# A change to a kernel

A Trainium2 kernel in raw Bass. Each change is traced through the code before it is run; then its result is given, and at the end why.

## The inputs

From the reference program:

~~~python
D_MODEL = 1024
BATCH = 1
SEQ = 256
DEPTH = 2
GRID_W = 64
CTX_LEN = 256
HEAD_DIM = 64
ATTN_HEADS = 8
KV_HEADS = 2
Q_PER_KV = ATTN_HEADS // KV_HEADS
ATTN_WIDTH = ATTN_HEADS * HEAD_DIM
KV_WIDTH = KV_HEADS * HEAD_DIM
WINDOW = 128
BLOCK = 128
FOURIER_GROUPS = 4
FOURIER_GROUP_DIM = 64
FOURIER_WIDTH = FOURIER_GROUPS * FOURIER_GROUP_DIM
CONV_GROUPS = 4
CONV_WIDTH = 256
CONV_TAPS = 3
MIX_WIDTH = ATTN_WIDTH + FOURIER_WIDTH + CONV_WIDTH
PROJ_SIZES = (ATTN_WIDTH, KV_WIDTH, KV_WIDTH, ATTN_WIDTH,
              FOURIER_WIDTH, FOURIER_WIDTH,
              CONV_WIDTH, CONV_WIDTH, CONV_WIDTH, CONV_WIDTH)
PROJ_WIDTH = 2 * ATTN_WIDTH + 2 * KV_WIDTH + 2 * FOURIER_WIDTH + 4 * CONV_WIDTH
ROPE_FREQS = HEAD_DIM // 4
ROPE_BASE = 10000.0
NORM_EPS = 1e-6
N_EVEN = (DEPTH + 1) // 2
N_ODD = DEPTH // 2
N_MOD = 9
D_FF = 2816
EPS = 1e-6
DA_HEADS = 4
DA_HD = 64
DA_VD = 2 * DA_HD
ML_HEADS = 4
ML_QK = 64
ML_V = 128
ML_CONV = 3
GLA_HEADS = 4
GLA_K = 128
CHUNK = 64
def setup_inputs(seed=0):
    out = dict(first_inputs(seed))
    for name, value in second_inputs(seed + 1).items():
        if name != "x":
            out[name + "_2"] = value
    return out
def setup_inputs(seed=0):
    import zlib
    import numpy as np
    out = dict(_drawn_inputs(seed))
    spreads = {}
    factors = {'b_mod': 3.092,
     'sink': 21.561,
     'conv_b': 8.0,
     'mlstm_conv_b_2': 3.831,
     'mlstm_norm_g_2': 3.322}
    for name, (base, spread) in spreads.items():
        noise = np.random.default_rng([zlib.crc32(name.encode()), seed]).standard_normal(out[name].shape)
        drawn = base * np.exp(spread * noise) if base else spread * noise
        out[name] = jnp.asarray(drawn.astype(out[name].dtype))
    for name, factor in factors.items():
        out[name] = (out[name] * factor).astype(out[name].dtype)
    return out
~~~

## The kernel

This version passes the check below. Parts that the changes do not touch are left out, as marked.

~~~python
import math
from contextlib import ExitStack
import numpy as np
import concourse.bass as bass
from concourse import mybir
F32 = mybir.dt.float32
U32 = mybir.dt.uint32
F32R = mybir.dt.float32r
ALU = mybir.AluOpType
ACT = mybir.ActivationFunctionType
AX = mybir.AxisListType
P = 128
D = 1024
KC = D // P
SEQ = 256
CTX = 256
NT = SEQ + CTX
TT = NT // P
# ... lines 19 to 31 left out
GLA_HEADS = 4
CHUNK = 64
LAM_INIT = 0.8 - 0.6 * math.exp(-0.3 * 0)
GLA_TAU = 16.0
STAGE = 2
RING = 4
DEEP = 4
LEAD = 3
# ... lines 40 to 96 left out
        self.kind, self.rises, self.kw, self.start = kind, rises, kw, {}
    def at(self, name, k=0):
        return self.start.get(name, 0) + k
# ... lines 100 to 114 left out
def plan():
    ph = []
    def add(kind, rises, **kw):
        ph.append(Phase(kind, rises, **kw))
# ... lines 119 to 125 left out
    def gemm(w, col0, n, evac, tok=(0, NT), src="h", ks=(KC,), row0=0, fed=True, peel=False, sumsq=None, hper=0, order=tuple(range(KC)), rises=None, **kw):
        per = 2 if evac == "tok" else len(ks)
        r = gemm_rises(n, per, evac, fed, sumsq, (tok[1] - tok[0]) // SEQ)
        for name, count in (rises or {}).items():
            r[name] = r.get(name, 0) + count
        host = None
        if hper:
            host, hosted = take(hper * (n // 4))
            r.update(hosted)
        add("gemm", r, hper=hper, host=host, order=order, w=w, col0=col0, n=n, evac=evac, tok=tok, src=src, ks=ks,
            per=per, step=2 if evac == "tok" else 4, row0=row0, fed=fed, peel=peel or not fed or sumsq == "resid", sumsq=sumsq, **kw)
# ... lines 137 to 159 left out
    for l in range(DEPTH):
        both = l < DEPTH - 1
# ... lines 162 to 175 left out
        else:
            gemm(("w_in", l), 0, 4, "copy", tok=(0, nt), dst=0, extra="post_c",
                 rises={"rstd_ready": 1, "added": 4, "presq": 3, "pre_added": 2})
            gemm(("w_in", l), 768, 4, "copy", tok=(0, nt), dst=6, extra="sum_c", rises={"presq": 1, "ms_sum": 1, "rms_ready": 1, "diag_ready": 1})
            gemm(("w_in", l), 1280, 4, "copy", tok=(0, nt), dst=10, extra="pre_c", norm=(1, 0), first=0, done=(0, 0, 0),
                 rises={"rstd_ready": 1, "t_ready": 8, "hi_ready": 6, "h_ready": 4})
            add("gates", {"gates_done": 1}, nt=nt)
            gemm(("w_in", l), 1792, 4, "copy", tok=(0, nt), dst=14, extra="pre_c", norm=(1, 0), first=4, done=(8, 6, 4),
                 rises={"hi_ready": 2, "h_ready": 4})
# ... lines 185 to 194 left out
        if both:
            gemm(("w_out", l), 0, 4, "post", tok=(0, nt), dst=0, l=l, sumsq="y", hper=4, order=OUT_ORDER, clear=True, adds=4,
                 rises={"sq_used": 4, "sums_clear": 1})
# ... lines 198 to 200 left out
        else:
            gemm(("w_out", l), 0, 4, "post", tok=(0, nt), dst=0, l=l, sumsq="y", hper=2, order=OUT_ORDER, clear=True, adds=4, extra="sum_ctx2", norm=(2, 0), first=-3, done=(0, 0, 0),
                 rises={"sq_used": 4, "sums_clear": 1, "ms_sum": 1, "rms_ready": 1, "diag_ready": 1, "rstd_ready": 1, "presq": 4, "pre_added": 2, "t_ready": 2})
# ... lines 204 to 206 left out
    for l in range(DEPTH):
        last = l == DEPTH - 1
        if l:
            modvec(1, l, (0, 1, 2))
        def ffn(i, nt, hpers):
            w = ("ffn_w_in_2", l, i)
            if (l, i) == (0, 0):
                add("head", {"unit_done": 4, "w_hi": 4, "w_ready": 4, "c_done": 2, **{f"bank_free{b}": 1 for b in range(4)}, "ms_sum": 2, "rms_ready": 2,
# ... lines 215 to 218 left out
            for half in range(2):
                if (l, i, half) == (0, 0, 0):
                    gemm(w, 2 * P, 2 * FH - 4, "swiglu", tok=(0, nt), dst=2, hper=hpers[0])
                    modvec(1, 0, (0,), (1,))
                else:
                    gemm(w, half * FH * P, 2 * FH, "swiglu", tok=(0, nt), dst=0, hper=hpers[2 * half])
                gemm(("ffn_w_out_2", l, i), 0, KC, "resid", tok=(0, nt), src="g", ks=(6, 5), row0=half * FH, l=l, g=2 * i,
                     sumsq="resid" if half else None, fed=not (last and i and half), peel=i and half, hper=hpers[2 * half + 1])
# ... lines 227 to 233 left out
        if l == 0:
            gemm(w, 0, 8, "copy", dst=0, hper=2)
            add("rotary", {"roped2": 1, "lam_e": 1}, half=0)
            gemm(w, 1024, 2, "tok", dst="vda")
            add("rotary", {"roped2": 1}, half=1)
            gemm(w, 1536, 4, "copy", dst=8, hper=2)
            add("presplit", {"small_hi": 1, "small_lo": 1, "lam_ready": 1}, l=l)
            gemm(w, 2048, 2, "tok", dst="vm")
            add("rows", {"gate_rows": 1, "gate_bias": 1, "gate_ln": 1, "rows_ready": 1})
            gemm(w, 2560, 4, "copy", dst=12, fed=False, hper=2)
# ... lines 244 to 248 left out
            gemm(("even_w_out_2", 0), 0, 8, "resid", l=l, g=1, sumsq="resid")
        else:
            add("presplit", {"small_hi": 1, "small_lo": 1}, l=l)
            gemm(w, 0, 4, "copy", tok=(0, SEQ), dst=0)
            add("decay_gates", {"lr_done": 1, "lr_sb": 1, "z_done": 8, "z_sb": 8})
# ... lines 254 to 263 stand in the diff
    norm("final", SEQ)
    add("store", {"out_T": 4, "out_sb": 4})
    total = {}
    for p in ph:
        p.start = dict(total)
        for k, v in p.rises.items():
            total[k] = total.get(k, 0) + v
    return ph, total
def build_program(nc, t, const, out):
    phases, total = plan()
    seen = {}
    with ExitStack() as stack:
        def sb(name, shape, dt=F32):
            return stack.enter_context(nc.sbuf_tensor(name, shape, dt))
        sizes = {"resid": KC * NT, "big": 24 * NT, "hT": KC * NT, "mixT": KC * NT, "vtok": TT * D + TT * ML_HEADS, "stage": STAGE * KC * P,
                 "scr": 2 * RING * KC * P, "modw": 2 * KC * SEG,
# ... lines 280 to 286 left out
        def over(name, base, at, shape, dt=F32):
            return nc.alloc_sbuf_tensor_at(name, shape, dt, offset=base_of[base] + 4 * at)
        resid = over("resid", "resid", 0, [P, KC, NT])
        big = over("big", "big", 0, [P, 24 * NT])
        big3 = big[:, :].rearrange("p (c n) -> p c n", n=NT)
        vtok = over("vtok", "vtok", 0, [P, TT, D])
        vda = over("vda", "vtok", 0, [P, TT, 4, P])
        vm = over("vm", "vtok", TT * 4 * P, [P, TT, 4, P + 1])
        hT = over("hT", "hT", 0, [P, KC, NT])
        mixT = over("mixT", "mixT", 0, [P, KC, NT])
        stage = over("stage", "stage", 0, [P, STAGE, KC, P])
        scr = over("scr", "scr", 0, [P, 2 * RING * KC * P])
        modw = over("modw", "modw", 0, [P, 2, KC, SEG])
        deep = over("deep", "modw", 0, [P, DEEP, KC, P])
        wgate_p = [over(f"wgate_{n}", "big", (20 + 2 * i) * NT, [P, KC, P], F32R) for i, n in enumerate(("hi", "lo"))]
        wlr_p = [over(f"wlr_{n}", at, 0, [P, KC, 64], F32R) for n, at in (("hi", "wfbd"), ("lo", "svec"))]
        h_hi = over("h_hi", "hT", 0, [P, KC, NT], F32R)
        h_lo = over("h_lo", "mixT", 0, [P, KC, NT], F32R)
        g_hi = over("g_hi", "big", 0, [P, 12, NT], F32R)
        g_lo = over("g_lo", "big", 12 * NT, [P, 12, NT], F32R)
        w_hi = over("w_hi", "scr", 0, [P, RING, KC, P], F32R)
        w_lo = over("w_lo", "scr", 4096, [P, RING, KC, P], F32R)
# ... lines 309 to 318 left out
        ps = stack.enter_context(nc.psum_tensor("ps", [P, 8, BANK], F32))
        epsc = sb("epsc", [P, 1])
# ... lines 321 to 335 left out
        small = sb("small", [P, 256])
# ... lines 337 to 341 left out
        def S(name):
            if name not in sems:
                sems[name] = stack.enter_context(nc.semaphore(name))
            return sems[name]
        def up(ins, name, times=1, by=1):
            seen[name] = seen.get(name, 0) + times * by
            return ins.then_inc(S(name), by)
# ... lines 349 to 358 left out
        ident = C("ident")
# ... lines 360 to 383 left out
        def turns(eng, n, step, peel=False):
# ... lines 385 to 418 left out
        def sp_setup(eng, p):
            vectors(eng, rows1, ROWS1)
            eng.dma_start(ident, const[:, 0:P]).then_inc(S("rows_in"), 16)
# ... lines 422 to 453 left out
        def sp_segment(eng, p, i, per_turn, x):
# ... lines 455 to 464 left out
            eng.dma_start(modb[0:2, par, :], b[l:l + 1, cols].broadcast_to([2, SEG])).then_inc(mod_full[par], 16)
# ... lines 466 to 475 left out
        def sp_four(eng, p, w, cols, segments=False):
# ... lines 477 to 492 left out
        def sp_gemm(eng, p):
            k = p.kw
            w, ks, u0, per, step = weight(k["w"]), k["ks"], p.at("unit_done"), k["per"], k["step"]
# ... lines 496 to 498 left out
            for i, js, _ in turns(eng, k["n"], step):
                for j in js:
                    for s in range(per):
                        u = u0 + j * per + s
                        slot, full, _, again = arrival(u)
                        if u >= STAGE:
                            eng.wait_ge(S("w_ready"), i * (step * per) + (u - again + 1))
# ... lines 506 to 518 left out
        def sp_store(eng, p):
            for tile in range(2):
                for half in range(2):
                    eng.wait_ge(S("out_sb"), 2 * tile + half + 1)
                    eng.dma_start(out[tile * P:(tile + 1) * P, half * 512:half * 512 + 512],
                                  vtok[:, tile, half * 512:half * 512 + 512]).then_inc(S("out_written"), 16)
            eng.wait_ge(S("out_written"), 64)
        mm, tr = nc.tensor.matmul, nc.tensor.transpose
# ... lines 527 to 590 left out
        def pe_post_sums(eng, p, v, used, ready, k):
            eng.wait_ge(S("sq_used"), used)
            pe_half_sums(v, [sqsum[:, v * SEQ:(v + 1) * SEQ]], True, False)
            eng.wait_ge(S("sq_ready"), ready)
# ... lines 595 to 672 left out
        def pe_gemm(eng, p):
            k = p.kw
            a, b = k["tok"]
            ks, u0, per, step, evac = k["ks"], p.at("unit_done"), k["per"], k["step"], k["evac"]
# ... lines 677 to 679 left out
            def weights(i, u):
                eng.wait_ge(S("w_ready"), i * (step * per) + (u + 1))
# ... lines 682 to 812 left out
        def act_cross(eng, p):
            l, u0, used = p.kw["l"], p.at("unit_done"), p.at("sq_used")
            def keep(half, k):
                cols = slice(half * SEQ, (half + 1) * SEQ)
                eng.wait_ge(S("unit_done"), u0 + k + 1) if half else eng.wait_ge(S("x_done"), p.at("x_done", k + 1))
# ... lines 818 to 847 left out
        def act_head(eng, p):
# ... lines 849 to 858 left out
            def gate(half, q):
                cols, bank = slice(half * SEQ, (half + 1) * SEQ), 2 * q + 1 - half
                eng.wait_ge(S("c_done"), p.at("c_done", q + 1)) if half else eng.wait_ge(S("unit_done"), u0 + 2 * q + 2)
# ... lines 862 to 884 left out
        def act_split(eng, u, i=0, turn=0, rounds=1):
            slot, full, arrived, _ = arrival(u, i, turn)
            eng.wait_ge(full, arrived)
            if u >= RING:
                eng.wait_ge(S("unit_done"), i * turn + (u - RING + 1))
            up(act(w_hi[:, u % RING], slot, ACT.Copy), "w_hi", rounds)
        def act_feed(eng, p, units=range(LEAD)):
            for s in units:
                act_split(eng, p.at("unit_done") + s)
        def act_high(p, c, x, nt, **kw):
            up(act(h_hi[:, c, 0:nt], x, ACT.Copy, **kw), "hi_ready")
        def act_presplit(eng, p):
# ... lines 897 to 899 left out
            eng.wait_ge(S("unit_done"), p.at("unit_done"))
            if p.kw["l"] == 0:
                eng.wait_ge(S("roped2"), p.at("roped2"))
                eng.wait_ge(S("lam_e"), p.at("lam_e"))
                up(act(small[:, 162:164], small[:, 160:162], ACT.Exp), "lam_ready")
            up(act(parts[0][:, :, :], w[:, :, :], ACT.Copy), "small_hi")
        def act_gemm(eng, p):
            k = p.kw
            a, b = k["tok"]
            n = b - a
            u0, per, step, evac = p.at("unit_done"), k["per"], k["step"], k["evac"]
            turn = per * step
            if p.at("decayed"):
                eng.wait_ge(S("decayed"), p.at("decayed"))
            for i, js, rounds in turns(eng, k["n"], step, peel=k["peel"]):
                for j in js:
                    for x in splits(p, i, j, rounds):
                        if rounds > 1:
# ... lines 918 to 925 stand in the diff
                        act(small[:, 212:213], epsc[:, :], ACT.Sqrt)
                    if evac == "swiglu" and j % 2 == 0:
                        eng.wait_ge(S("unit_done"), i * turn + (u0 + j + 1))
                        eng.wait_ge(S(f"bank_free{j + 1}"), p.at(f"bank_free{j + 1}") + i)
                        up(act(sg[:, j // 2, 0:n], ps[:, j, 0:n], ACT.Silu), f"bank_free{j}", rounds)
                    elif evac == "tok":
                        eng.wait_ge(S("unit_done"), i * turn + (u0 + 2 * j + 2))
                        up(act(tok_dst(k, i, j, 0), tok_out(j, 0), ACT.Copy), f"bank_free{2 * j}", rounds)
                    elif evac == "copy" and j % 2 and not k["sumsq"]:
                        eng.wait_ge(S("unit_done"), i * turn + (u0 + j + 1))
                        up(act(gemm_dst(k, i, j, n), ps[:, j, 0:n], ACT.Copy), f"bank_free{j}", rounds)
                    if evac == "post":
                        eng.wait_ge(S("unit_done"), u0 + j + 1)
                        act_square(eng, p, ps[:, j, 0:n], i, j, rounds)
                        for v in range(n // SEQ):
                            last = act_post_half(eng, p, k["l"], j, k["dst"] + j, v)
                        up(last, f"bank_free{j}")
                    elif k["sumsq"] and i * step + j == k["n"] - 1:
                        act(small[:, 212:213], epsc[:, :], ACT.Sqrt)
# ... lines 945 to 951 left out
                    elif k["sumsq"]:
# ... lines 953 to 959 left out
        def tok_dst(k, i, j, half):
            tiles = slice(2 * half, 2 * half + 2)
            if k["dst"] == "vtok":
                return vtok[:, tiles, bass.ds(i * (2 * SEQ) + (k["dst0"] + j) * SEQ, SEQ)].rearrange("p a (g n) -> p a g n", n=P)
            return {"vda": vda, "vm": vm}[k["dst"]][:, tiles, 2 * j:2 * j + 2, 0:P]
        def gemm_dst(k, i, j, n):
            return big[:, bass.ds(i * (4 * NT) + (k["dst"] + j) * NT, n)]
        def act_store(eng, p):
            for g in (1, 3):
                eng.wait_ge(S("out_T"), g + 1)
                eng.wait_ge(S("out_sb"), g)
                up(act(vtok[:, g // 2, (g % 2) * 512:(g % 2) * 512 + 512], ps[:, g, :], ACT.Copy), "out_sb")
        V = nc.vector
        def link(ins):
            chain["dve"] += 1
            ins.then_inc(S("dve_chain"), 1)
            nc.vector.wait_ge(S("dve_chain"), chain["dve"])
        def dve_setup(eng, p):
            for z in (svec[:, :, :, :], wfbd[:, :, :], modb[:, :, :], wgate[:, :, :], gateb[:, :], wlr[:, :, :]):
                V.memset(z, 0.0).then_inc(S("zeroed"), 1)
            V.memset(epsc[:, :], EPS).then_inc(S("eps_set"), 1)
# ... lines 981 to 1086 left out
        def dve_pre_half(eng, p, v, m, n, after_first=None):
# ... lines 1088 to 1115 left out
        def dve_head(eng, p):
# ... lines 1117 to 1128 left out
            def gated(half, q):
                cols, bank, n = slice(half * SEQ, (half + 1) * SEQ), 2 * q + 1 - half, 2 * (1 - half) + q + 1
                eng.wait_ge(S("sg_half"), p.at("sg_half", n))
                if half == 0:
                    eng.wait_ge(S("unit_done"), u0 + 2 * q + 2)
# ... lines 1134 to 1172 left out
        def dve_split(eng, u, i=0, turn=0, rounds=1):
            eng.wait_ge(S("w_hi"), i * turn + (u + 1))
            up(V.tensor_tensor(w_lo[:, u % RING], arrival(u)[0], w_hi[:, u % RING].bitcast(F32), ALU.subtract), "w_ready", rounds)
        def dve_feed(eng, p, units=range(LEAD)):
            for s in units:
                dve_split(eng, p.at("unit_done") + s)
# ... lines 1179 to 1185 left out
        def dve_gemm(eng, p):
            k = p.kw
            a, b = k["tok"]
            n = b - a
            u0, per, step, evac = p.at("unit_done"), k["per"], k["step"], k["evac"]
            turn = per * step
            def evacuate(i, j, rounds):
                if evac == "post" or evac in ("copy", "swiglu") and (j % 2) != (evac == "swiglu"):
                    return
                eng.wait_ge(S("unit_done"), i * turn + (u0 + j * per + per))
                if evac == "swiglu":
# ... lines 1197 to 1199 left out
                    cols = bass.ds(i * (2 * NT) + (k["dst"] + j // 2) * NT, n)
# ... lines 1201 to 1205 left out
                elif evac == "resid":
                    gate = modA[2 + k["l"]][:, :, :, :].rearrange("p s c v -> p (s c v)")
                    for v in range(n // SEQ):
# ... lines 1209 to 1213 left out
                        if k["sumsq"] and i * step + j == k["n"] - 1 and (v + 1) * SEQ < n:
                            up(last, "half_evac")
                    up(last, f"bank_free{j}", rounds)
                elif evac == "tok":
# ... lines 1218 to 1220 left out
            for i, js, rounds in turns(eng, k["n"], step, peel=k["peel"]):
                for j in js:
# ... lines 1223 to 1225 left out
                    for x in splits(p, i, j, rounds):
                        if rounds > 1:
                            dve_split(eng, u0 + x, i, turn, rounds)
                        else:
                            dve_split(eng, u0 + i * turn + x)
# ... lines 1231 to 1236 stand in the diff
                        dve_extra(eng, p, j)
        def pool_sums(eng, p, n, items, step):
            if p.at("ms_sum"):
                eng.wait_ge(S("ms_sum"), p.at("ms_sum"))
            up(nc.gpsimd.memset(sqsum[:, :], 0.0), "sums_clear")
            eng.wait_ge(S("sums_clear"), p.at("sums_clear", 1))
            for i, js, rounds in turns(eng, items - 1, step):
                for j in js:
                    eng.wait_ge(S("sq_ready"), i * step + (p.at("sq_ready") + j + 1))
                    if p.at("sq_used") + j:
                        eng.wait_ge(S("sq_used"), i * step + (p.at("sq_used") + j))
# ... lines 1248 to 1251 left out
        def pool_add_square(eng, p, cols, slot, ready, used):
            eng.wait_ge(S("sq_ready"), ready)
# ... lines 1254 to 1262 left out
        def pool_cross(eng, p):
            ready, used = p.at("sq_ready"), p.at("sq_used")
            for k in range(3):
                pool_add_square(eng, p, slice(0, SEQ), k % 2, ready + k + 1, used + k)
            pool_add_square(eng, p, slice(SEQ, NT), 0, ready + 5, used + 3)
            pool_pairs(eng, p)
            for k in (1, 2):
                pool_add_square(eng, p, slice(SEQ, NT), k % 2, ready + 5 + k, used + 3 + k)
        def pool_head(eng, p):
            pool_pairs(eng, p)
        def pool_gemm(eng, p):
            k = p.kw
            if k["evac"] == "post":
                n = k["tok"][1] - k["tok"][0]
                if k.get("extra") == "sum_ctx2":
                    pool_pairs(eng, p)
                if k["clear"]:
                    eng.wait_ge(S("unit_done"), p.at("unit_done", 1))
# ... lines 1281 to 1287 left out
            elif p.kw["sumsq"]:
                eng.wait_ge(S("unit_done"), p.at("unit_done", 1))
# ... lines 1290 to 1301 left out
        def conv3(x, y, taps, w, bias, sets, done=None):
# ... lines 1303 to 1307 left out
            ins = G.tensor_tensor(y[:, :, 0:SEQ - 1], y[:, :, 0:SEQ - 1], tap2[:, :, 1:SEQ], ALU.add)
# ... lines 1309 to 1405 left out
        def act_mix1(eng, p):
# ... lines 1407 to 1423 left out
            def exps(n):
# ... lines 1425 to 1428 left out
                up(act(probs[:, n % 4, 0:kt * P], ps[:, n % 4, 0:kt * P], ACT.Exp, bias=nm[:, n:n + 1], scale=HD ** -0.5,
                       accum_out=rsum[:, n:n + 1]), "probs_raw")
# ... lines 1431 to 1552 left out
        ssq = small[:, 168:200]
# ... lines 1554 to 1680 left out
        def act_even(eng, p):
            evacuated(eng, p)
            def exps(i):
# ... lines 1684 to 1687 left out
                for c in range(2):
                    n = 2 * i + c
                    b = 2 * (i % 3) + c
                    up(act(probs2[:, b, 0:kt * P], ps[:, b, 0:kt * P], ACT.Exp, bias=nm[:, n:n + 1], scale=HD ** -0.5,
                           accum_out=rsum[:, n:n + 1]), "probs_raw")
# ... lines 1693 to 1722 left out
            def square_mem(h):
                eng.wait_ge(S("mem_done"), p.at("mem_done", 2 * h + 2))
                for tile in range(TT):
# ... lines 1726 to 1728 left out
                    act(junk, mtok[:, tile, h, :], ACT.Square, accum_out=ssq[:, 16 + 4 * tile + h:17 + 4 * tile + h]).then_inc(S("act_chain"), 1)
# ... lines 1730 to 1792 left out
        def dve_even(eng, p):
# ... lines 1794 to 1863 left out
            for j in range(8):
# ... lines 1865 to 1869 left out
                if j == 2:
                    dve_feed(eng, p, (0, 1))
                if j == 5:
                    dve_feed(eng, p, (2,))
            eng.wait_ge(S("roots"), p.at("roots", 1))
            up(V.reciprocal(ssq[:, 0:16], ssq[:, 0:16]), "rstds")
            memory(7)
            eng.wait_ge(S("roots"), p.at("roots", 2))
            up(V.reciprocal(ssq[:, 16:32], ssq[:, 16:32]), "rstds")
            eng.wait_ge(S("rstds"), p.at("rstds", 2))
            rs = ssq[:, 16:32].rearrange("p (t h) -> p t h", h=4)
            for h in range(ML_HEADS):
                m = mtok[:, :, h, :]
                up(V.tensor_tensor(m, m, rs[:, :, h].unsqueeze(2).broadcast_to([P, TT, P]), ALU.mult), "mem_normed")
            for h in range(DA_HEADS):
                eng.wait_ge(S("hi_ready"), p.at("hi_ready", h + 1))
                up(V.scalar_tensor_tensor(h_lo[:, h, :], ps[:, h, :], small[:, 165:166], h_hi[:, h, :].bitcast(F32), ALU.mult, ALU.subtract), "h_ready")
            eng.wait_ge(S("osig"), p.at("osig", 1))
            for h in range(ML_HEADS):
                eng.wait_ge(S("mem_T"), p.at("mem_T", h + 1))
                up(V.scalar_tensor_tensor(mixT[:, 4 + h, :], ps[:, 4 + h, :], cols2[:, ML_G + h:ML_G + h + 1], big3[:, 12 + h, :], ALU.mult, ALU.mult),
# ... lines 1891 to 1894 left out
        def pool_even(eng, p):
            evacuated(eng, p)
            up(G.memset(vm[:, :, :, P:P + 1], 1.0), "ones_set")
            for c in range(4):
                w = [cols2[:, MCONV_W + tap * 4 + c:MCONV_W + tap * 4 + c + 1] for tap in range(3)]
                conv3(big3[:, 8 + c, :], big3[:, 16 + c, :], (convt[:, 0, :], convt[:, 1, :]), w, cols2[:, MCONV_B + c:MCONV_B + c + 1], 2,
                      "conv_lin" if c == 3 else None)
            eng.wait_ge(S("rstds"), p.at("rstds", 1))
# ... lines 1903 to 1914 stand in the diff
        bend, blast, eblast = small[:, 0:8], small[:, 32:64], small[:, 64:96]
        STREAMS = [(d, h) for d in range(2) for h in range(GLA_HEADS)]
        def pe_decay_gates(eng, p):
            for name in ("bank_free4", "bank_free5", "bank_free6", "bank_free7", "mod_sum0", "mod_sum1", "mod_kept"):
# ... lines 1919 to 1921 left out
            for i, (d, h) in enumerate(STREAMS):
                if i >= 4:
                    eng.wait_ge(S("z_sb"), p.at("z_sb", i - 3))
                r = slice(32 * d, 32 * d + 16)
                up(mm(ps[:, 4 + i % 4, :], wgla[r, h * P:h * P + P], lrT[r, :], start=True, stop=True), "z_done")
# ... lines 1927 to 1933 stand in the diff
                    last = tr(ps[:, i % 4, a * P:a * P + P], ckd[:, i, a * P:a * P + P], ident)
                up(last, "ckd_T")
            for i, (d, h) in enumerate(STREAMS):
                eng.wait_ge(S("ckd_sb"), p.at("ckd_sb", i + 1))
                if i >= 4:
                    eng.wait_ge(S("st_sb"), p.at("st_sb", i - 3))
                for a in range(2):
                    last = mm(ps[:, 4 + i % 4, 0:SEQ], ckdT[:, i, a * P:a * P + P], vtok[:, 2 + a, h * SEQ:h * SEQ + SEQ], start=a == 0, stop=a == 1)
                up(last, "st_done")
            for i, (d, h) in enumerate(STREAMS):
# ... lines 1944 to 1951 stand in the diff
                              start=True, stop=True)
                up(last, "a_done")
            eng.wait_ge(S("xkd_sb"), p.at("xkd_sb", 8))
            eng.wait_ge(S("a_sb"), p.at("a_sb", 8))
            for i, (d, h) in enumerate(STREAMS):
# ... lines 1957 to 1977 stand in the diff
                    for a in range(2):
                        last = tr(ps[:, 4 + h, half * SEQ + a * P:half * SEQ + a * P + P], otok[:, a, h, half * P:half * P + P], ident)
                up(last, "o_T")
        def act_decay_gates(eng, p):
            eng.wait_ge(S("lr_done"), p.at("lr_done", 1))
            up(act(lrT, ps[0:64, 4, :], ACT.Copy), "lr_sb")
        def act_decays(eng, p, j):
            if p.kw["decays"] == "k" and j == 0:
                eng.wait_ge(S("z_sb"), p.at("z_sb"))
                for d in range(2):
                    alink(act(softplus[d], gates_of(d), ACT.Abs))
            if p.kw["decays"] == "k" and j in (1, 2):
                alink(act(softplus[j - 1], softplus[j - 1], ACT.Exp, scale=-1.0))
            if p.kw["decays"] == "k" and j == 3:
# ... lines 1992 to 2026 stand in the diff
        def dve_decay_gates(eng, p):
            for i in range(8):
                eng.wait_ge(S("z_done"), p.at("z_done", i + 1))
                up(V.tensor_scalar(big3[:, 16 + i, :], ps[:, 4 + i % 4, :], cols2[:, GLA_B + i:GLA_B + i + 1], None, ALU.add), "z_sb")
        def dve_decays(eng, p, j):
            d = p.kw["decays"]
            eng.wait_ge(S("la_ln"), p.at("la_ln"))
            for h in (2 * j, 2 * j + 1):
                i = 4 * d + h
                z = big3[:, 16 + i, :].rearrange("p (s n) -> p s n", s=2)
                link(V.scalar_tensor_tensor(z, z, 0.0, softplus[d][:, 2 * h:2 * h + 2, :], ALU.min, ALU.subtract))
                back = slice(None, None, -1) if d else slice(None)
                bc, bx = big3[:, 16 + i, SEQ:NT], big3[:, 16 + i, 0:SEQ]
                V.tensor_tensor_scan(bc[:, back], ones[:, 0:SEQ], bc[:, back], 0.0, ALU.mult, ALU.add)
                link(V.tensor_tensor_scan(bx[:, back], restart[:, d, :][:, back], bx[:, back], 0.0, ALU.mult, ALU.add))
                end = bc[:, 0:1] if d else bc[:, SEQ - 1:SEQ]
# ... lines 2043 to 2086 stand in the diff
                up(V.scalar_tensor_tensor(mixT[:, c, 0:SEQ], ps[:, 4 + c // 2, c % 2 * SEQ:c % 2 * SEQ + SEQ], cols2[:, GLA_G + c % 2:GLA_G + c % 2 + 1],
                                          big3[:, 8 + c, 0:SEQ], ALU.mult, ALU.mult), "o_gated")
                if c:
                    dve_low(eng, p, c - 1, c - 1, SEQ)
            dve_low(eng, p, KC - 1, KC - 1, SEQ)
        def pool_odd(eng, p):
            evacuated(eng, p)
            up(G.memset(amask, 0.0), "masked")
# ... lines 2095 to 2099 left out
        def _(eng):
            run(eng, {"cross": pool_cross, "head": pool_head, "squares": pool_squares, "gemm": pool_gemm, "mix1": pool_mix1, "even": pool_even, "odd": pool_odd})
        @block.sync
        def _(eng):
            run(eng, {"setup": sp_setup, "mask": sp_mask, "cross": sp_cross, "head": sp_head, "mod": sp_mod, "gemm": sp_gemm, "store": sp_store})
        @block.tensor
        def _(eng):
            run(eng, {"setup": pe_setup, "cross": pe_cross, "head": pe_head, "constants": pe_constants, "load": pe_load, "mod": pe_mod, "norm": pe_norm, "gemm": pe_gemm,
                      "mix1": pe_mix1, "rows": pe_rows_of_gates, "decay_gates": pe_decay_gates, "even": pe_even, "odd": pe_odd, "store": pe_store})
        @block.scalar
        def _(eng):
            run(eng, {"setup": act_setup, "cross": act_cross, "head": act_head, "load": act_load, "squares": act_squares, "feed": act_feed, "presplit": act_presplit, "gates": act_gates, "rows": act_rows_of_gates, "decay_gates": act_decay_gates, "norm": act_norm, "gemm": act_gemm,
                      "mix1": act_mix1, "even": act_even, "odd": act_odd, "store": act_store})
        @block.vector
        def _(eng):
            run(eng, {"setup": dve_setup, "cross": dve_cross, "head": dve_head, "constants": dve_constants, "load": dve_load, "feed": dve_feed, "presplit": dve_presplit, "rotary": dve_rotary, "rows": dve_rows_of_gates, "decay_gates": dve_decay_gates, "mod": dve_mod, "modvec": dve_modvec, "norm": dve_norm,
                      "gemm": dve_gemm, "mix1": dve_mix1, "even": dve_even, "odd": dve_odd, "store": dve_store})
    for name, n in total.items():
        assert seen.get(name, 0) == n, (name, seen.get(name, 0), n)
# ... lines 2119 to 2159 left out
~~~

## The check

Each version is built for the chip and then run in the instruction-level simulator with its race detector on. The run must end, and the outputs must be finite and agree with the reference within bounds. A version can fail by a data race, a semaphore race, a deadlock, NaN or inf, wrong values, a read of memory that it has not written, or a refusal by the build. The simulator fills memory that was never written with NaN and refuses most reads of bytes that still belong to an earlier tile.

## Change 1, to the kernel above

~~~diff
--- before.py
+++ after.py
@@ -254,10 +254,11 @@
             gemm(w, 512, 4, "copy", dst=4, decays="k", rises={"la_ln": 1})
             gemm(w, 1024, 2, "tok", dst="vtok", dst0=0, decays=0, rises={"la_ln": 1, "decayed": 4})
             gemm(w, 1536, 2, "tok", dst="vtok", dst0=2, decays=1, rises={"decayed": 4})
-            gemm(w, 2048, 8, "copy", tok=(0, SEQ), dst=8, fed=False)
-            add("odd", {"cums": 8, "c_exp": 8, "ckd": 8, "ckd_T": 8, "ckd_sb": 8, "st_done": 8, "st_sb": 8, "masked": 1,
-                        "x_exp": 8, "e_exp": 1, "x_in": 8, "xkd_T": 8, "xkd_sb": 8, "a_done": 8, "a_sb": 8,
-                        "u_done": 24, "u_sb": 24, "o_done": 4, "r_silu": 1, "o_sq": 8, "o_roots": 1, "o_normed": 4, "o_T": 4,
+            gemm(w, 2048, 8, "copy", tok=(0, SEQ), dst=8, fed=False, decays="x",
+                 rises={"c_exp": 8, "k_exp": 8, "cums": 8, "x_exp": 7, "q_exp": 7, "ckd": 7, "k_in": 7})
+            add("odd", {"x_exp": 1, "q_exp": 1, "ckd": 1, "k_in": 1, "ckd_T": 8, "ckd_sb": 8, "st_done": 8, "st_sb": 8, "masked": 1,
+                        "e_exp": 1, "x_in": 8, "q_in": 8, "xkd_T": 8, "xkd_sb": 8, "a_done": 8, "a_sb": 8,
+                        "u_done": 24, "u_sb": 24, "o_done": 8, "r_silu": 1, "o_sq": 8, "o_roots": 1, "o_normed": 4, "o_T": 4,
                         "o_gated": 8, **out_rises}, l=l)
             gemm(("odd_w_out_2", 0), 0, 8, "resid", tok=(0, SEQ), l=l, g=1, sumsq="resid")
         ffn(1, SEQ if last else NT, (0, 0, 0, 0) if last else (2, 4, 2, 0))
@@ -918,8 +919,10 @@
                             act_split(eng, u0 + x, i, turn, rounds)
                         else:
                             act_split(eng, u0 + i * turn + x)
-                    if "decays" in k:
+                    if k.get("decays") in ("k", 0, 1):
                         act_decays(eng, p, j)
+                    if k.get("decays") == "x":
+                        act_stream(eng, p, i * step + j)
                     if k.get("extra") == "sum_ctx2" and j == 0:
                         for q in range(4):
                             act_pair_square(eng, p, 1, q)
@@ -1231,6 +1234,8 @@
                     evacuate(i, j, rounds)
                     if k.get("decays") in (0, 1):
                         dve_decays(eng, p, j)
+                    if k.get("decays") == "x":
+                        dve_stream(eng, p, i * step + j)
                     if seg is not None:
                         dve_cols(eng, p, i, k["hper"], seg, rounds)
                     if "extra" in k:
@@ -1903,12 +1908,11 @@
             rs = ssq[:, 0:16].rearrange("p (t h) -> p t h", h=4)
             up(G.tensor_tensor(atok, atok, rs.unsqueeze(3).broadcast_to([P, TT, 4, P]), ALU.mult), "att_normed")
         lrT = diag[0:64, :]
-        ckd = scr[:, 512:2560].rearrange("p (i n) -> p i n", n=SEQ)
-        ckdT = scr[:, 2560:4608].rearrange("p (i n) -> p i n", n=SEQ)
-        state = scr[:, 4608:6656].rearrange("p (i n) -> p i n", n=SEQ)
+        ckd = big3[:, 16:24, SEQ:NT]
+        ckdT = scr[:, 3072:5120].rearrange("p (i n) -> p i n", n=SEQ)
+        state = big3[:, 16:24, SEQ:NT]
         amask = big3[:, 8:16, SEQ:NT]
         otok = big[:, 16 * NT:20 * NT].rearrange("p (a h e) -> p a h e", a=2, h=GLA_HEADS)
-        ojunk = big[:, 20 * NT:20 * NT + SEQ]
         softplus = [big3[:, 8:16, SEQ:NT], big3[:, 8:16, 0:SEQ]]
         def gates_of(d):
             return big3[:, 16 + 4 * d:20 + 4 * d, :].rearrange("p c (s n) -> p (c s) n", s=2)
@@ -1927,7 +1931,7 @@
         def pe_odd(eng, p):
             evacuated(eng, p)
             for i, (d, h) in enumerate(STREAMS):
-                eng.wait_ge(S("ckd"), p.at("ckd", i + 1))
+                eng.wait_ge(S("ckd"), p.at("ckd", i - 6))
                 if i >= 4:
                     eng.wait_ge(S("ckd_sb"), p.at("ckd_sb", i - 3))
                 for a in range(2):
@@ -1944,8 +1948,9 @@
                 eng.wait_ge(S("x_in"), p.at("x_in", i + 1))
                 eng.wait_ge(S("xkd_sb"), p.at("xkd_sb", i - 3)) if i >= 4 else eng.wait_ge(S("ckd_sb"), p.at("ckd_sb", 8))
                 for a in range(2):
-                    last = tr(ps[:, i % 4, a * P:a * P + P], hT[:, i, a * P:a * P + P], ident)
+                    last = tr(ps[:, i % 4, a * P:a * P + P], hT[:, i, SEQ + a * P:SEQ + a * P + P], ident)
                 up(last, "xkd_T")
+                eng.wait_ge(S("q_in"), p.at("q_in", i + 1))
                 eng.wait_ge(S("a_sb"), p.at("a_sb", i - 3)) if i >= 4 else eng.wait_ge(S("st_sb"), p.at("st_sb", 8))
                 for a in range(2):
                     last = mm(ps[:, 4 + i % 4, a * P:a * P + P], mixT[:, i, SEQ + a * P:SEQ + a * P + P], mixT[:, i, a * P:a * P + P],
@@ -1957,21 +1962,27 @@
                 for a in range(2):
                     mm(ps[:, h, a * SEQ:a * SEQ + SEQ], amask[:, i, a * P:a * P + P], vtok[:, a, h * SEQ:h * SEQ + SEQ],
                        start=d + a == 0, stop=False, skip_group_check=True)
+            def rows_of(d, st):
+                c = 3 - st if d else st
+                return c, slice(64 * (c % 2), 64 * (c % 2) + 64), c // 2
             for st in range(4):
-                for i, (d, h) in enumerate(STREAMS):
-                    c = 3 - st if d else st
-                    r, a, n = slice(64 * (c % 2), 64 * (c % 2) + 64), c // 2, 8 * st + i
+                for h in range(GLA_HEADS):
+                    m = 4 * st + h
                     if st:
-                        eng.wait_ge(S("u_sb"), p.at("u_sb", n - 7))
-                    last = mm(ps[r, h, a * SEQ:a * SEQ + SEQ], mixT[:, i, c * CHUNK:c * CHUNK + CHUNK], state[:, i, :],
-                              start=False, stop=True, skip_group_check=True)
+                        eng.wait_ge(S("u_sb"), p.at("u_sb", 2 * (m - 4) + 2))
+                    for d in range(2):
+                        c, r, a = rows_of(d, st)
+                        last = mm(ps[r, h, a * SEQ:a * SEQ + SEQ], mixT[:, 4 * d + h, c * CHUNK:c * CHUNK + CHUNK], state[:, 4 * d + h, :],
+                                  start=False, stop=True, skip_group_check=True)
+                        if st == 3:
+                            up(last, "o_done")
                     if st < 3:
-                        if n >= 4:
-                            eng.wait_ge(S("u_sb"), p.at("u_sb", n - 3))
-                        up(mm(ps[:, 4 + n % 4, 0:SEQ], hT[r, i, SEQ + a * P:SEQ + a * P + P], vtok[r, a, h * SEQ:h * SEQ + SEQ],
-                              start=True, stop=True), "u_done")
-                    elif d:
-                        up(last, "o_done")
+                        if m >= 2:
+                            eng.wait_ge(S("u_sb"), p.at("u_sb", 2 * (m - 2) + 2))
+                        for d in range(2):
+                            c, r, a = rows_of(d, st)
+                            up(mm(ps[:, 4 + 2 * (h % 2) + d, 0:SEQ], hT[r, 4 * d + h, a * P:a * P + P], vtok[r, a, h * SEQ:h * SEQ + SEQ],
+                                  start=True, stop=True), "u_done")
             for h in range(GLA_HEADS):
                 eng.wait_ge(S("o_normed"), p.at("o_normed", h + 1 if h < 2 else 4))
                 for half in range(2):
@@ -1992,35 +2003,39 @@
                 up(act(softplus[0], softplus[0], ACT.Ln, bias=1.0), "la_ln")
             if p.kw["decays"] == 0 and j == 0:
                 up(act(softplus[1], softplus[1], ACT.Ln, bias=1.0), "la_ln")
+        def act_x_exps(p, i):
+            b = big3[:, 16 + i, 0:SEQ]
+            up(act(hT[:, i, SEQ:NT], hT[:, i, SEQ:NT], ACT.Exp), "x_exp")
+            up(act(b, b, ACT.Exp, scale=1.0 / GLA_TAU), "q_exp")
+        def act_stream(eng, p, i):
+            if i == 0:
+                eng.wait_ge(S("decayed"), p.at("decayed"))
+                eng.wait_ge(S("unit_done"), p.at("unit_done"))
+            up(act(ckd[:, i, :], ckd[:, i, :], ACT.Exp, bias=bend[:, i:i + 1], scale=-1.0 / GLA_TAU), "c_exp")
+            up(act(mixT[:, i, SEQ:NT], big3[:, 16 + i, 0:SEQ], ACT.Exp, scale=-1.0 / GLA_TAU), "k_exp")
+            if i:
+                eng.wait_ge(S("cums"), p.at("cums", i))
+                act_x_exps(p, i - 1)
         def act_odd(eng, p):
             evacuated(eng, p)
             eng.wait_ge(S("decayed"), p.at("decayed"))
-            for i in range(8):
-                up(act(ckd[:, i, :], big3[:, 16 + i, SEQ:NT], ACT.Exp, bias=bend[:, i:i + 1], scale=-1.0 / GLA_TAU), "c_exp")
+            eng.wait_ge(S("cums"), p.at("cums"))
+            act_x_exps(p, 7)
             for i in range(8):
                 eng.wait_ge(S("ckd_T"), p.at("ckd_T", i + 1))
                 up(act(ckdT[:, i, :], ps[:, i % 4, 0:SEQ], ACT.Copy), "ckd_sb")
-            for i in range(8):
-                b = big3[:, 16 + i, 0:SEQ]
-                act(mixT[:, i, 0:SEQ], b, ACT.Exp, scale=1.0 / GLA_TAU)
-                act(mixT[:, i, SEQ:NT], b, ACT.Exp, scale=-1.0 / GLA_TAU)
-                eng.wait_ge(S("cums"), p.at("cums", i + 1))
-                up(act(hT[:, i, 0:SEQ], hT[:, i, 0:SEQ], ACT.Exp), "x_exp")
             up(act(eblast, blast, ACT.Exp), "e_exp")
             for i in range(8):
                 eng.wait_ge(S("xkd_T"), p.at("xkd_T", i + 1))
-                up(act(hT[:, i, SEQ:NT], ps[:, i % 4, 0:SEQ], ACT.Copy), "xkd_sb")
+                up(act(hT[:, i, 0:SEQ], ps[:, i % 4, 0:SEQ], ACT.Copy), "xkd_sb")
+            act_feed(eng, p)
             up(act(big3[:, 8:16, 0:SEQ], big3[:, 8:16, 0:SEQ], ACT.Silu), "r_silu")
+            act(small[:, 212:213], epsc[:, :], ACT.Sqrt)
             for h in range(GLA_HEADS):
-                eng.wait_ge(S("o_done"), p.at("o_done", h + 1))
-                for a in range(2):
-                    n = 2 * h + a
-                    if n:
-                        eng.wait_ge(S("o_sq"), p.at("o_sq", n))
-                    up(act(ojunk, ps[:, h, a * SEQ:a * SEQ + SEQ], ACT.Square, accum_out=ssq[:, n:n + 1]), "o_sq")
+                eng.wait_ge(S("o_done"), p.at("o_done", 2 * h + 2))
+                up(act(big3[:, 20 + h, 0:SEQ], ps[:, h, 0:SEQ], ACT.Square, accum_out=ssq[:, 2 * h:2 * h + 1]), "o_sq")
             eng.wait_ge(S("o_sq"), p.at("o_sq", 8))
             up(act(ssq[:, 0:8], ssq[:, 0:8], ACT.Sqrt, scale=1.0 / (2 * P), bias=epsc[:, :]), "o_roots")
-            act_feed(eng, p)
             for c in range(KC):
                 eng.wait_ge(S("o_gated"), p.at("o_gated", c + 1))
                 act_high(p, c, mixT[:, c, 0:SEQ], SEQ)
@@ -2043,44 +2058,63 @@
                 ends = bx.rearrange("p (c k) -> p c k", k=CHUNK)[:, :, 0 if d else CHUNK - 1]
                 V.tensor_scalar(blast[:, 4 * i:4 * i + 4], ends, 1.0 / GLA_TAU, None, ALU.mult)
                 up(V.tensor_scalar(bend[:, i:i + 1], end, 1.0 / GLA_TAU, None, ALU.mult), "decayed")
+        def dve_keys(eng, p, i, ready):
+            h = i % 4
+            eng.wait_ge(S("c_exp"), p.at("c_exp", ready))
+            up(V.tensor_tensor(ckd[:, i, :], ckd[:, i, :], big3[:, 4 + h, SEQ:NT], ALU.mult), "ckd")
+            eng.wait_ge(S("k_exp"), p.at("k_exp", ready))
+            up(V.tensor_tensor(mixT[:, i, SEQ:NT], big3[:, 4 + h, 0:SEQ], mixT[:, i, SEQ:NT], ALU.mult), "k_in")
+        def dve_stream(eng, p, i):
+            if i == 0:
+                eng.wait_ge(S("decayed"), p.at("decayed"))
+                eng.wait_ge(S("unit_done"), p.at("unit_done"))
+            bx = big3[:, 16 + i, 0:SEQ]
+            up(V.scalar_tensor_tensor(hT[:, i, SEQ:NT].rearrange("p (c k) -> p c k", k=CHUNK), bx.rearrange("p (c k) -> p c k", k=CHUNK),
+                                      -1.0 / GLA_TAU, blast[:, 4 * i:4 * i + 4].unsqueeze(2).broadcast_to([P, 4, CHUNK]),
+                                      ALU.mult, ALU.add), "cums")
+            if i:
+                dve_keys(eng, p, i - 1, i)
         def dve_odd(eng, p):
             evacuated(eng, p)
-            eng.wait_ge(S("decayed"), p.at("decayed"))
-            for i in range(8):
-                bx = big3[:, 16 + i, 0:SEQ]
-                up(V.scalar_tensor_tensor(hT[:, i, 0:SEQ].rearrange("p (c k) -> p c k", k=CHUNK), bx.rearrange("p (c k) -> p c k", k=CHUNK),
-                                          -1.0 / GLA_TAU, blast[:, 4 * i:4 * i + 4].unsqueeze(2).broadcast_to([P, 4, CHUNK]),
-                                          ALU.mult, ALU.add), "cums")
-            for i, (d, h) in enumerate(STREAMS):
-                eng.wait_ge(S("c_exp"), p.at("c_exp", i + 1))
-                up(V.tensor_tensor(ckd[:, i, :], ckd[:, i, :], big3[:, 4 + h, SEQ:NT], ALU.mult), "ckd")
+            dve_keys(eng, p, 7, 0)
+            def queries(i):
+                h = i % 4
+                eng.wait_ge(S("x_exp"), p.at("x_exp", i - 6))
+                up(V.tensor_tensor(hT[:, i, SEQ:NT], big3[:, 4 + h, 0:SEQ], hT[:, i, SEQ:NT], ALU.mult), "x_in")
+                eng.wait_ge(S("q_exp"), p.at("q_exp", i - 6))
+                up(V.scalar_tensor_tensor(mixT[:, i, 0:SEQ], big3[:, h, 0:SEQ], P ** -0.5, big3[:, 16 + i, 0:SEQ], ALU.mult, ALU.mult), "q_in")
+            queries(0)
+            queries(1)
             for i in range(8):
                 eng.wait_ge(S("st_done"), p.at("st_done", i + 1))
                 up(V.tensor_copy(state[:, i, :], ps[:, 4 + i % 4, 0:SEQ]), "st_sb")
+                if i + 2 < 8:
+                    queries(i + 2)
             eng.wait_ge(S("masked"), p.at("masked", 1))
-            for i, (d, h) in enumerate(STREAMS):
-                eng.wait_ge(S("x_exp"), p.at("x_exp", i + 1))
-                V.scalar_tensor_tensor(mixT[:, i, 0:SEQ], big3[:, h, 0:SEQ], P ** -0.5, mixT[:, i, 0:SEQ], ALU.mult, ALU.mult)
-                V.tensor_tensor(mixT[:, i, SEQ:NT], big3[:, 4 + h, 0:SEQ], mixT[:, i, SEQ:NT], ALU.mult)
-                up(V.tensor_tensor(hT[:, i, 0:SEQ], big3[:, 4 + h, 0:SEQ], hT[:, i, 0:SEQ], ALU.mult), "x_in")
             for i, (d, h) in enumerate(STREAMS):
                 eng.wait_ge(S("a_done"), p.at("a_done", i + 1))
                 up(V.copy_predicated(amask[:, i, :].rearrange("p (a q) -> p a q", a=2),
                                      gmask[:, d, :].bitcast(U32).unsqueeze(1).broadcast_to([P, 2, P]),
                                      ps[:, 4 + i % 4, 0:SEQ].rearrange("p (a q) -> p a q", a=2)), "a_sb")
+            dve_feed(eng, p)
             eng.wait_ge(S("e_exp"), p.at("e_exp", 1))
             for st in range(3):
-                for i, (d, h) in enumerate(STREAMS):
-                    c, n = 3 - st if d else st, 8 * st + i
-                    eng.wait_ge(S("u_done"), p.at("u_done", n + 1))
-                    up(V.scalar_tensor_tensor(state[:, i, :], state[:, i, :], eblast[:, 4 * i + c:4 * i + c + 1], ps[:, 4 + n % 4, 0:SEQ],
-                                              ALU.mult, ALU.add), "u_sb")
+                for h in range(GLA_HEADS):
+                    eng.wait_ge(S("u_done"), p.at("u_done", 2 * (4 * st + h) + 2))
+                    for d in range(2):
+                        i, c = 4 * d + h, 3 - st if d else st
+                        up(V.scalar_tensor_tensor(state[:, i, :], state[:, i, :], eblast[:, 4 * i + c:4 * i + c + 1], ps[:, 4 + 2 * (h % 2) + d, 0:SEQ],
+                                                  ALU.mult, ALU.add), "u_sb")
+            for h in range(GLA_HEADS):
+                eng.wait_ge(S("o_done"), p.at("o_done", 2 * h + 2))
+                link(V.tensor_copy(big3[:, 16 + h, 0:SEQ], ps[:, h, SEQ:NT]))
+                up(V.tensor_tensor_reduce(big3[:, 20 + h, SEQ:NT], big3[:, 16 + h, 0:SEQ], big3[:, 16 + h, 0:SEQ], 1.0, 0.0, ALU.mult, ALU.add,
+                                          ssq[:, 2 * h + 1:2 * h + 2]), "o_sq")
             eng.wait_ge(S("o_roots"), p.at("o_roots", 1))
             link(V.reciprocal(ssq[:, 0:8], ssq[:, 0:8]))
             for h in range(GLA_HEADS):
                 up(V.tensor_tensor(otok[:, :, h, :], ps[:, h, :].rearrange("p (a e) -> p a e", a=2),
                                    ssq[:, 2 * h:2 * h + 2].unsqueeze(2).broadcast_to([P, 2, SEQ]), ALU.mult), "o_normed")
-            dve_feed(eng, p)
             eng.wait_ge(S("r_silu"), p.at("r_silu", 1))
             for c in range(KC):
                 eng.wait_ge(S("o_T"), p.at("o_T", c // 2 + 1))
~~~

### Trace

1. Hunks in order.
   - Plan: the column-2048 gemm gets `decays="x"` and rises c_exp 8, k_exp 8, cums 8, x_exp/q_exp/ckd/k_in 7. `odd` gets the eighth of each, q_in 8, o_done 8.
   - ACT and DVE gemm: `act_stream` and `dve_stream` run per column j.
   - Buffers: `ckd` and `state` both become `big3[:, 16:24, SEQ:NT]`, `ckdT` becomes `scr[3072:5120]`, and `ojunk` is removed.
   - PE: shifted ckd wait, x keys read from hT's upper half, q_in wait, recurrence in (d=0, d=1) pairs on banks 4+2*(h%2)+d.
   - ACT odd: x/q exps of stream 7 only, feed moved up, Square of the first half of bank h.
   - DVE odd: `queries`, feed moved up, paired updates, copy and reduce of the second half of bank h.

2. Do the counts meet the final assert? `act_stream` runs for 0..7: c_exp 8, k_exp 8, x/q_exp for 0..6. `act_x_exps(p, 7)` adds the eighth. `dve_keys` runs 0..6, then 7. o_done rises only at st=3: 4*2=8. u_done is 3*4*2=24. o_sq is 4 on ACT plus 4 on DVE. All match. The `turns` body is left out. fed=False sets peel, and n=8 with step 4 leaves one ordinary turn and one peeled, so rounds is 1.

3. Do the offset waits name the right stream? In `odd`, ckd starts at 7, so `p.at("ckd", i - 6)` is 8+(i-7): 1 for i=0, 5 for i=4, 8 for i=7. `x_exp` and `q_exp` follow the same form. `dve_keys(eng, p, 7, 0)` waits c_exp and k_exp at their start, 8. In the gemm, `dve_keys(i-1, i)` waits for i. ACT waits cums i before exponentiating stream i-1. Each is exact.

4. Do the early writes damage the gemm's source? h_hi lies on hT and h_lo on mixT, and this gemm has tok=(0, SEQ). `hT[:, i, SEQ:NT]` and `mixT[:, i, SEQ:NT]` are outside its reads. Earlier gemms read all NT columns, but both stream functions wait `p.at("unit_done")` at i=0, the end of those units. `decayed` at 8 orders bend, blast and the scans before their reads, including the same-engine reads of blast.

5. Is `big3[:, 16+i, 0:SEQ]` overwritten too soon by q_exp? DVE reads it for cums(i), and ACT waits for that count. The new exponential is consumed by `queries` after q_exp. The values also agree: exp(b/16) times q times P**-0.5, as before.

6. Can ACT and DVE block each other in the gemm? At j=3 ACT splits its weights, emits c_exp/k_exp for 3, and waits cums 3, made by DVE after evacuating column 2. Unit 2 was fed earlier (LEAD is 3). DVE's keys for 2 wait c_exp 3, already issued by ACT at j=2. There is no cycle.

7. `state` over `ckd`: DVE writes state[0] after st_done 1. PE issues the st matmuls after all eight ckd transposes and completes matmuls in order, so no ckd read remains. The x_in wait of PE for stream i is met by `queries(0)`, `queries(1)` and the calls inside the state loop up to stream 7. They need only x_exp and q_exp, which ACT issues before ckd_sb. This closes without a deadlock.

8. hT roles: x_in is in SEQ:NT, PE transposes it into bank i%4, ACT copies it to 0:SEQ, and u reads `hT[r, 4*d+h, a*P:...]`. The a matmul needs k_in as well as q_in. All k_in instructions precede the q_in ones on DVE's FIFO queue, so the q_in count covers them.

9. Recurrence: m=0 writes banks 4 and 5, m=1 banks 6 and 7, m=2 waits u_sb 2 before banks 4 and 5. m=4 waits u_sb 2 for state and 6 for its banks; m=11 waits u_sb 20. The two u matmuls use opposite row halves (st=0: chunks 0 and 3) but different banks. Each old state is read by the o matmul before its u_done, so DVE's update is safe.

10. Early feed: ckdT overlaps w_hi slot 3 and w_lo slot 0. ACT feeds after xkd_T 8, which follows all st matmuls; DVE feeds after a_done 8. ACT feeds after xkd_T 8 and DVE reaches `dve_feed` without needing anything ACT does after the feed. It closes.

11. End of odd, SBUF. ACT writes `big3[:, 20+h, 0:SEQ]` after o_done, behind all q_in. DVE writes `big3[:, 16+h, 0:SEQ]`, linked before the reduce reads it. The reduce output goes over state[4+h], last read by the d=1 matmul counted in o_done 2h+2. Otok is written only after all o_done and o_roots. The reduce has two SBUF inputs, legal on VectorE.

12. End of odd, PSUM. For h=0 both engines wait the same `p.at("o_done", 2 * h + 2)`, count 2. ACT then squares `ps[:, h, 0:SEQ]`; DVE copies `ps[:, h, SEQ:NT]`. SEQ is 256 fp32, so the halves are bytes 0..1023 and 1024..2047 of one 2 KiB bank, on all 128 partitions. Does anything order them? The removed code had ACT square both halves, with DVE touching the bank only after o_roots. Now o_sq is waited on only at 8, after all reads. h=2 has the same pair on bank 2, and h=3 on bank 3 at o_done 8. Nothing orders the pair. The Trainium skill's PSUM page says ScalarE and VectorE accesses to one bank and quadrant collide, reads against reads and disjoint columns included, with wrong data as well as an error.

13. Weighing: counts, aliases and waits close. The one open access is the unordered ACT/DVE pair on bank h, released by the same increment in four places. Whether the race detector reports two reads is not shown, which leaves a real chance of a pass. The forecast is a PSUM bank conflict at the o_sq stage.

Verdict before the run: it fails with a data race (chance of passing: 42 in 100).

### Result

The version failed with a data race.

~~~text
PsumBankConflict: PSUM bank conflict (core 0): Activation READ(ps) and the earlier DVE READ(ps) both use PSUM bank 0, partitions 0-31, and nothing orders them: the earlier instruction is DVE instruction #1771 and engine Activation is only synchronized with DVE instructions through #1766.
Prior Instruction I-17821 : DVE TensorCopy wait:S[o_done]>=2 out=[dt.float32@big_50_set+8192:[[12288, 128], [1, 256]]] in=[dt.float32@ps_set+256:[[4096, 128], [1, 256]]]  update:S[dve_chain]++1
Current Instruction I-13896 : ACT Activation wait:S[o_done]>=2 out=[dt.float32@big_50_set+10240:[[12288, 128], [1, 256]], dt.float32@small_set+168:[[256, 128], [1, 1]]] in=[dt.float32@ps_set:[[4096, 128], [1, 256]], 0, 1, 0] func=ActivationFunctionType.Square  update:S[o_sq]++1
~~~

## Trying a fix

Step 12 found it. The ACT Square reads `ps` from offset 0 and DVE TensorCopy I-17821 reads it from 256, both in bank 0, both released by `o_done` >= 2. ACT is synchronized only through DVE #1766, before #1771. Each bank needs copy-to-Square ordering.

~~~diff
--- before.py
+++ after.py
@@ -259,5 +259,5 @@
             add("odd", {"x_exp": 1, "q_exp": 1, "ckd": 1, "k_in": 1, "ckd_T": 8, "ckd_sb": 8, "st_done": 8, "st_sb": 8, "masked": 1,
                         "e_exp": 1, "x_in": 8, "q_in": 8, "xkd_T": 8, "xkd_sb": 8, "a_done": 8, "a_sb": 8,
-                        "u_done": 24, "u_sb": 24, "o_done": 8, "r_silu": 1, "o_sq": 8, "o_roots": 1, "o_normed": 4, "o_T": 4,
+                        "u_done": 24, "u_sb": 24, "o_done": 8, "o_moved": 4, "r_silu": 1, "o_sq": 8, "o_roots": 1, "o_normed": 4, "o_T": 4,
                         "o_gated": 8, **out_rises}, l=l)
             gemm(("odd_w_out_2", 0), 0, 8, "resid", tok=(0, SEQ), l=l, g=1, sumsq="resid")
@@ -2034,4 +2034,5 @@
             for h in range(GLA_HEADS):
                 eng.wait_ge(S("o_done"), p.at("o_done", 2 * h + 2))
+                eng.wait_ge(S("o_moved"), p.at("o_moved", h + 1))
                 up(act(big3[:, 20 + h, 0:SEQ], ps[:, h, 0:SEQ], ACT.Square, accum_out=ssq[:, 2 * h:2 * h + 1]), "o_sq")
             eng.wait_ge(S("o_sq"), p.at("o_sq", 8))
@@ -2108,5 +2109,6 @@
             for h in range(GLA_HEADS):
                 eng.wait_ge(S("o_done"), p.at("o_done", 2 * h + 2))
-                link(V.tensor_copy(big3[:, 16 + h, 0:SEQ], ps[:, h, SEQ:NT]))
+                up(V.tensor_copy(big3[:, 16 + h, 0:SEQ], ps[:, h, SEQ:NT]), "o_moved")
+                eng.wait_ge(S("o_moved"), p.at("o_moved", h + 1))
                 up(V.tensor_tensor_reduce(big3[:, 20 + h, SEQ:NT], big3[:, 16 + h, 0:SEQ], big3[:, 16 + h, 0:SEQ], 1.0, 0.0, ALU.mult, ALU.add,
                                           ssq[:, 2 * h + 1:2 * h + 2]), "o_sq")
~~~

Each Square now follows the DVE copy out of its bank, for all four h; the reduce reads only SBUF and may still run beside it. DVE waits for its own copy as `link` did, so no cycle arises. `o_moved` rises 4 times, matching the plan, and `o_sq` stays at 8. The risks are one more semaphore against the limit and a later fault that this conflict hid. The printed code shows neither, so a pass is likely. Chance of passing: 84 in 100.

The patched version passed the check.

The pass confirms the cause and ends the run without a hidden second fault; it was not run on a chip. The patch cures the fault on all four banks: `o_moved` puts each Square after the DVE copy from its bank. It gives up the overlap of those two reads, which the rule forbids, fixes the copy as the first of the two where either order would do, and takes one more semaphore. The split stays: a Square may still run beside the reduce of its own bank and DVE's next copy.

## Why change 1 failed

The rule comes from the Trainium skill's PSUM page and from the message: two engines must not use one bank × quadrant unordered, reads and disjoint columns included. Before the change ACT squared both halves itself, and DVE read the bank only after `o_roots`. By that page a chip would be harmed where the reads overlap: `PSUM_COLLISION`, status 1004 and mostly wrong data for colliding readers. This was not run on a chip.

The trace in hindsight. The forecast was right, and step 12 decided it. The result settles step 13's doubt, "Whether the race detector reports two reads": it does. In the failing version the like pairs on banks 1 to 3 were not reported, since the check stopped at the first; the patched version orders all four and passes. Step 2's `turns` and `rounds` reading and step 6's feed order rested on left-out lines. The stream, alias and recurrence code of steps 3 to 10 stands unchanged in the patched version.

To carry over. When two of TensorE, ScalarE and VectorE use the same PSUM bank and quadrant, as when a reduction is split between ScalarE and VectorE, check that something orders the two accesses, directly or through other waits, even if both only read and their columns are disjoint.
